# A change to a kernel

A Trainium2 kernel in Tile. Each change is traced through the code before it is run; then its result is given, and at the end why.

## The reference

~~~python
import numpy as np
def setup_inputs():
    B, H, S = (2, 8, 2112)
    max_rel = 16
    return {'logits': np.random.randn(B, H, S, S).astype(np.float32), 'rel_bias': np.random.randn(H, 2 * max_rel + 1).astype(np.float32)}
def reference(logits, rel_bias):
    B, H, S, _ = logits.shape
    max_rel = 16
    pos = np.arange(S)
    rel = pos[:, None] - pos[None, :]
    rel_clipped = np.clip(rel, -max_rel, max_rel) + max_rel
    bias = rel_bias[:, rel_clipped].copy()
    logits = logits + bias[None, :, :, :]
    logits = logits - logits.max(axis=-1, keepdims=True)
    exp = np.exp(logits)
    return (exp / exp.sum(axis=-1, keepdims=True)).astype(np.float32)
import numpy as _np_drawn
_drawn = setup_inputs
def setup_inputs():
    _np_drawn.random.seed(92544728)
    return _drawn()
~~~

## The kernel

This version passes the check below.

~~~python
from contextlib import ExitStack
import concourse.bass as bass
import concourse.tile as tile
from concourse import bass_utils, mybir
from concourse._compat import with_exitstack
FP32 = mybir.dt.float32
I32 = mybir.dt.int32
ACTF = mybir.ActivationFunctionType
ALU = mybir.AluOpType
ENG = mybir.EngineType
@with_exitstack
def kernel_body(
    ctx: ExitStack,
    tc: tile.TileContext,
    logits: bass.AP,
    rel_bias: bass.AP,
    out: bass.AP,
):
    nc = tc.nc
    P = 128
    B, H, S, S2 = logits.shape
    assert S == S2
    MR = 16
    W = 2 * MR + 1
    NB = S // W
    K = H // 2
    assert NB * W == S and 2 * NB == P and H % 2 == 0
    FW = S + W - 1
    BIG = 3.0e38
    NBUF = 4
    SIZES = [6, 5, 6, 5, 6, 5]
    R = max(SIZES)
    assert sum(SIZES) == W
    CH = [(b, sum(SIZES[:i]), r) for b in range(B) for i, r in enumerate(SIZES)]
    NT = len(CH)
    assert NT % NBUF == 0
    io = ctx.enter_context(tc.tile_pool(name="io", bufs=1))
    X = [io.tile([P, R * S], FP32, tag=f"X{b}", name=f"X{b}") for b in range(NBUF)]
    F = io.tile([P, FW], FP32, tag="F", name="F")
    rbP = io.tile([P, H // 2, W], FP32, tag="rbP", name="rbP")
    rbK = io.tile([P, W], FP32, tag="rbK", name="rbK")
    rest = io.tile([P, NB], FP32, tag="rest", name="rest")
    nmax = io.tile([P, NBUF * R], FP32, tag="nmax", name="nmax")
    tot = io.tile([P, NBUF * R], FP32, tag="tot", name="tot")
    rec = io.tile([P, NBUF * R], FP32, tag="rec", name="rec")
    ps = ctx.enter_context(tc.tile_pool(name="ps", bufs=1, space=bass.MemoryType.PSUM))
    Z = ps.tile([P, 512], FP32, tag="Z", name="Z")
    eq, lt, gt = (Z[:, i * NB : (i + 1) * NB] for i in range(3))
    def view(t, offset, dims):
        return bass.AP(tensor=t.tensor, offset=t.offset + offset, ap=[[list(t.ap[0])[0], P]] + dims)
    def rows(t, k, m, s0, n):
        b, j, r = CH[m]
        return bass.AP(
            tensor=t.tensor,
            offset=t.offset + (b * H * S + j + s0) * S + k * (2 * S * S),
            ap=[[W * S, P], [1, n * S]],
        )
    with tc.tile_critical(no_gpsimd_drain=True):
        ld = [nc.alloc_semaphore(f"ld{b}") for b in range(NBUF)]
        st = [nc.alloc_semaphore(f"st{b}") for b in range(NBUF)]
        added = nc.alloc_semaphore("added")
        expd = nc.alloc_semaphore("expd")
        scaled = nc.alloc_semaphore("scaled")
        scaledA = nc.alloc_semaphore("scaledA")
        inv = nc.alloc_semaphore("inv")
        invA = nc.alloc_semaphore("invA")
        rb = nc.alloc_semaphore("rb")
        idx = nc.alloc_semaphore("idx")
        dve = nc.alloc_semaphore("dve")
        def take(eng, sem, n):
            eng.wait_ge(sem, n).then_inc(sem, -n)
        def load(k, m):
            b, r = m % NBUF, CH[m][2]
            nc.sync.dma_start(out=X[b][:, 0 : r * S], in_=rows(logits, k, m, 0, r)).then_inc(ld[b], 16)
        def store(k, m, s0=0, n=None):
            b, n = m % NBUF, n or CH[m][2]
            if s0 < DV:
                take(nc.sync, scaled, DV)
            if s0 + n > DV:
                take(nc.sync, scaledA, s0 + n - DV)
            nc.sync.dma_start(
                out=rows(out, k, m, s0, n), in_=X[b][:, s0 * S : (s0 + n) * S]
            ).then_inc(st[b], 16)
        for m in range(NBUF):
            load(0, m)
        rbB = view(F, 0, [[1, H * W]])
        nc.scalar.dma_start(
            out=rbB,
            in_=bass.AP(tensor=rel_bias.tensor, offset=rel_bias.offset, ap=[[0, P], [1, H * W]]),
        ).then_inc(rb, 16)
        for p0 in (0, NB):
            nc.gpsimd.iota(
                F[p0 : p0 + NB, H * W : H * W + NB], pattern=[[-1, NB]], base=0,
                channel_multiplier=1, allow_small_or_imprecise_dtypes=True,
            ).then_inc(idx, 1)
        v = nc.vector
        done = [0]
        def then(ins):
            done[0] += 1
            ins.then_inc(dve, 1)
        def settle():
            take(v, dve, done[0])
            done[0] = 0
        v.wait_ge(idx, 2)
        iq = F[:, H * W : H * W + NB]
        for m, op in ((eq, ALU.is_equal), (lt, ALU.is_gt), (gt, ALU.is_lt)):
            then(v.tensor_scalar(out=m, in0=iq, scalar1=0.0, scalar2=None, op0=op))
        v.wait_ge(rb, 16)
        for h in range(2):
            p = slice(h * NB, (h + 1) * NB)
            src = bass.AP(tensor=F.tensor, offset=F[p].offset + h * W,
                          ap=[[list(F.ap[0])[0], NB], [2 * W, K], [1, W]])
            then(v.tensor_copy(out=rbP[p], in_=src))
        settle()
        def strip(k):
            then(v.tensor_copy(out=rbK[:, :], in_=rbP[:, bass.ds(k, 1), :]))
            settle()
            low, high = rbK[:, W - 1 : W], rbK[:, 0:1]
            blocks = view(F, MR, [[W, NB], [1, W]])
            then(v.tensor_tensor(out=blocks, in0=view(eq, 0, [[1, NB], [0, W]]),
                                 in1=view(rbK, W - 1, [[0, NB], [-1, W]]), op=ALU.mult))
            then(v.tensor_scalar(out=rest, in0=lt, scalar1=low, scalar2=None, op0=ALU.mult))
            then(v.tensor_copy(out=F[:, 0:MR], in_=low.to_broadcast([P, MR])))
            then(v.tensor_copy(out=F[:, FW - MR : FW], in_=high.to_broadcast([P, MR])))
            settle()
            then(v.scalar_tensor_tensor(out=rest, in0=gt, scalar=high, in1=rest, op0=ALU.mult, op1=ALU.add))
            settle()
            then(v.tensor_tensor(out=blocks, in0=blocks, in1=view(rest, 0, [[1, NB], [0, W]]), op=ALU.add))
            settle()
        def row(m, i):
            return X[m % NBUF][:, i * S : (i + 1) * S]
        def col(t, m, i, n=1):
            c = m % NBUF * R + i
            return t[:, c : c + n]
        DV = 3
        def add(m):
            take(v, ld[m % NBUF], 16)
            j, r = CH[m][1:]
            for i in range(r):
                v.tensor_tensor_reduce(
                    out=row(m, i), in0=row(m, i), in1=F[:, W - 1 - j - i : W - 1 - j - i + S],
                    scale=-1.0, scalar=BIG, op0=ALU.add, op1=ALU.min, accum_out=col(nmax, m, i),
                ).then_inc(added, 1)
        def exps(m):
            for i in range(CH[m][2]):
                take(nc.scalar, added, 1)
                nc.scalar.activation(
                    out=row(m, i), in_=row(m, i), func=ACTF.Exp, scale=-1.0, bias=col(nmax, m, i),
                    accum_out=col(tot, m, i),
                ).then_inc(expd, 1)
        def scale(m):
            r = CH[m][2]
            take(v, expd, r)
            v.reciprocal(out=col(rec, m, 0, r), in_=col(tot, m, 0, r)).then_inc(inv, 1)
            v.wait_ge(inv, 1).then_inc(inv, -1)
            v.sem_inc(invA, 1)
            for i in range(DV):
                v.tensor_scalar_mul(out=row(m, i), in0=row(m, i), scalar1=col(rec, m, i)).then_inc(scaled, 1)
        def scale_rest(m):
            take(nc.scalar, invA, 1)
            for i in range(DV, CH[m][2]):
                nc.scalar.activation(
                    out=row(m, i), in_=row(m, i), func=ACTF.Copy, scale=col(rec, m, i),
                ).then_inc(scaledA, 1)
        with nc.Fori(0, K, 1, engines=[ENG.DVE]) as k:
            strip(k)
            for m in range(NT):
                add(m)
                scale(m)
        with nc.Fori(0, K, 1, engines=[ENG.Activation]):
            for m in range(NT):
                exps(m)
                scale_rest(m)
        def turn(k, first, stop):
            for n in range(first, stop):
                store(k + n // NT, n % NT)
                take(nc.sync, st[(n - 1) % NBUF], 16)
                load(k + (n + 3) // NT, (n + 3) % NT)
        store(0, 0)
        with nc.Fori(0, K - 1, 1, engines=[ENG.SP]) as k:
            turn(k, 1, NT + 1)
        turn(K - 1, 1, NT - 3)
        for m in range(NT - 3, NT - 1):
            store(K - 1, m)
        r = CH[NT - 1][2]
        store(K - 1, NT - 1, 0, DV)
        store(K - 1, NT - 1, DV, r - DV)
        for b in range(NBUF):
            take(nc.sync, st[b], 32 if b == (NT - 1) % NBUF else 16)
_INS = ['logits', 'rel_bias']
_OUTS = [((2, 8, 2112, 2112), 'float32')]
def kernel(**inputs):
    import numpy as _np
    import concourse.bacc as _bacc
    import concourse.tile as _tile
    from concourse import mybir as _mybir
    from concourse.bass_utils import run_bass_kernel_spmd as _run
    nc = _bacc.Bacc("TRN2", target_bir_lowering=False, num_devices=1)
    arrays, args = {}, []
    for name in _INS:
        a = _np.ascontiguousarray(inputs[name])
        if a.dtype.kind in "iu":
            a = a.astype(_np.int64)
        arrays[f"in_{name}_dram"] = a
        args.append(nc.dram_tensor(f"in_{name}_dram", a.shape, _mybir.dt.from_np(a.dtype), kind="ExternalInput").ap())
    for i, (shape, dtype) in enumerate(_OUTS):
        dt = _mybir.dt.from_np(_np.dtype(dtype))
        args.append(nc.dram_tensor(f"out_{i}_dram", shape, dt, kind="ExternalOutput").ap())
    with _tile.TileContext(nc) as tc:
        kernel_body(tc, *args)
    r = _run(nc, [arrays], core_ids=[0])
    got = tuple(r.results[0][f"out_{i}_dram"] for i in range(len(_OUTS)))
    return got[0]
~~~

## The check

Each version is built for the chip and then run in the instruction-level simulator with its race detector on. The run must end, and the outputs must be finite and agree with the reference within bounds. A version can fail by a data race, a semaphore race, a deadlock, NaN or inf, wrong values, a read of memory that it has not written, or a refusal by the build. The simulator fills memory that was never written with NaN and refuses most reads of bytes that still belong to an earlier tile. Tile gives a tile its slot at its first write; tiles of one tag take their slots in the order in which the code first writes them, while other ready work may be reordered; a deadlock over slots is found when the kernel is built. The race detector takes semaphore waits and drains, with what follows from them, as order. Queue order serves between TensorE's matmuls and transposes, except in the row-tile case below; on another engine it does not order a compute instruction's write after an earlier compute instruction's read, whatever the distance. It also counts as data races, when nothing orders them, two engines on one PSUM bank and 32-partition quadrant, reads included; two matmuls from different row tiles of one tiling mode into one bank and quadrant; and two Pool instructions in which different Q7 cores both read or both write the same 16 partitions, the cores being counted from each operand's start partition. A wait on an engine's compute instruction covers its earlier compute instructions. Most reads of SBUF or PSUM bytes last written under another tensor's name are refused, padding included.

## Change 1, to the kernel above

~~~diff
--- before.py
+++ after.py
@@ -65,6 +65,7 @@
         inv = nc.alloc_semaphore("inv")
         invA = nc.alloc_semaphore("invA")
         rb = nc.alloc_semaphore("rb")
+        zero = nc.alloc_semaphore("zero")
         idx = nc.alloc_semaphore("idx")
         dve = nc.alloc_semaphore("dve")
         def take(eng, sem, n):
@@ -83,10 +84,13 @@
             ).then_inc(st[b], 16)
         for m in range(NBUF):
             load(0, m)
-        rbB = view(F, 0, [[1, H * W]])
+        Q = 32
+        step = list(F.ap[0])[0]
+        nc.gpsimd.memset(F[:, 0 : H * W], 0.0).then_inc(zero, 1)
+        nc.scalar.wait_ge(zero, 1)
         nc.scalar.dma_start(
-            out=rbB,
-            in_=bass.AP(tensor=rel_bias.tensor, offset=rel_bias.offset, ap=[[0, P], [1, H * W]]),
+            out=bass.AP(tensor=F.tensor, offset=F.offset, ap=[[Q * step, P // Q], [1, H * W]]),
+            in_=bass.AP(tensor=rel_bias.tensor, offset=rel_bias.offset, ap=[[0, P // Q], [1, H * W]]),
         ).then_inc(rb, 16)
         for p0 in (0, NB):
             nc.gpsimd.iota(
@@ -106,6 +110,8 @@
         for m, op in ((eq, ALU.is_equal), (lt, ALU.is_gt), (gt, ALU.is_lt)):
             then(v.tensor_scalar(out=m, in0=iq, scalar1=0.0, scalar2=None, op0=op))
         v.wait_ge(rb, 16)
+        then(v.stream_shuffle(out=F[:, 0 : H * W], in_=F[:, 0 : H * W], mask=[0] * Q))
+        settle()
         for h in range(2):
             p = slice(h * NB, (h + 1) * NB)
             src = bass.AP(tensor=F.tensor, offset=F[p].offset + h * W,
~~~

### Trace

1. The hunks.
- Hunk 1 allocates semaphore `zero`.
- Hunk 2 removes `rbB`, adds a Pool `memset` of `F[:, 0:264]` that increments `zero`, and adds a ScalarE wait on it. The bias DMA now writes partitions 0, 32, 64, 96 only and still increments `rb` by 16.
- Hunk 3 adds an in-place VectorE `stream_shuffle` on `F[:, 0:264]` with `mask=[0] * 32`, counted on `dve`, then `settle()`.

2. Numbers. W = 33, NB = 64, K = 4, H*W = 264, FW = 2112 + 32 = 2144. The iotas write columns 264..327 of `F`. No tile is added, so space is unchanged. `rbB` had no other use, and no wait is removed.

3. Memset against DMA. Both write `F[0,32,64,96][0:264]`. `memset(...).then_inc(zero, 1)` takes `zero` from 0 to 1. `nc.scalar.wait_ge(zero, 1)` stands before `dma_start` on the issuing queue, so the write after write is ordered. One increment meets one wait, outside any loop, so the semaphore is unambiguous.

4. The DMA destination `[[32*step, 4], [1, 264]]`. Is the partition step in the right dim? The Trainium skill, DMA: Bandwidth & Descriptors, says the descriptor generator takes the partition from dim 0 and mis-addresses when a later dim steps partitions. Here the step of 32 rows sits in dim 0, and the later dim is a run of 264 inside a 2144-element row. The last partition is 96, in bounds. The source `[[0, 4], [1, 264]]` repeats, which is allowed for a source. The four rows each receive all 264 biases. Whether a DMA's dim 0 may step more than one row, the Trainium skill does not say; this stays a small build risk.

5. Who writes what the shuffle reads? Columns 0..263 of all 128 partitions are written under the name `F` by the memset, and four rows again by the DMA. `v.wait_ge(rb, 16)` follows DMA completion, which follows the `zero` wait, which follows the memset. No unwritten byte is read.

6. Shuffle values. The mask has 32 entries, a 32-way permute, all selecting lane 0. Partitions 0..31 take partition 0, 32..63 take 32, 64..95 take 64, 96..127 take 96. Each source row maps onto itself, so the in-place form cannot destroy a source value. Every partition then holds the 264 biases, the same content as the old broadcast. Operands are fp32 in SBUF, both starting at partition 0, legal for VectorE.

7. VectorE neighbours of the shuffle. Before it stand three `tensor_scalar` ops reading `iq` (columns 264..327) and writing `Z`; the shuffle touches columns 0..263 only, so nothing overlaps. `done` is 3, then 4 with the shuffle; `settle()` waits `dve >= 4` and subtracts 4. The two `rbP` copies read `F` after that wait, raise `dve` to 2, and the existing `settle()` returns it to 0. `strip(0)` writes `F` only after that, and trips k = 1, 2, 3 start from `dve` = 0 as before.

8. Pool neighbours of the memset. The Pool queue is now: memset (partitions 0..127), iota 1 (`p0 = 0`, partitions 0..63), iota 2 (`p0 = 64`, partitions 64..127). Does any wait stand on the Pool queue between them? `zero` is waited on by ScalarE only, and `idx` by VectorE only. No Pool wait or drain exists. The Trainium skill, GPSIMD Engine Reference, warns that consecutive Pool instructions are no barrier between Q7 cores.

9. Cores, counted from each operand's start partition.
- Memset, start 0: core c writes partitions 16c..16c+15, so cores 4..7 write 64..127.
- Iota 1, start 0: cores 0..3 write 0..63, the same cores as in the memset. No conflict.
- Iota 2, start 64: cores 0..3 write 64..127. Partitions 64..79 are written by core 4 in the memset and by core 0 in iota 2; 80..95 by cores 5 and 1; 96..111 by 6 and 2; 112..127 by 7 and 3.
The two iotas alone cover disjoint partitions, which is why the original had no such pair.

10. Do the disjoint columns (0..263 against 264..327) close it? The check's rule names two Pool instructions in which different cores both write the same 16 partitions; it sets no condition on bytes. Memset and iota 2 meet it, and step 8 found nothing that orders them on any schedule.

11. The rest. The SP loads, stores and the ScalarE loop are untouched; the ScalarE loop merely starts after `zero` reaches 1, which the memset supplies without waiting on anything, so no cycle forms.

12. Weighing. The strided DMA destination could be refused at build time, but no stated rule makes that certain. Values, semaphores and written bytes close in steps 3, 5, 6 and 7. The unordered memset and second iota match the Q7 rule on every schedule, in the preamble. The forecast is a data race on `F` partitions 64..127, reported at the second iota.

Verdict before the run: it fails with a data race (chance of passing: 10 in 100).

### Result

The version failed with a data race.

~~~text
RaceCondition: Serialization hazard (Pool instruction with Q7 core 4 writing SBUF partitions 64-79 then Pool instruction with Q7 core 0 writing SBUF partitions 64-79): the earlier instruction is Pool instruction #5 and engine Pool is only synchronized with Pool instructions through #4 when the current instruction issues; two Q7 cores both reading, or both writing, the same 16 SBUF partitions at the same time can corrupt data and hang the Pool engine (seen on trn2 hardware). Make the Pool engine wait for the earlier instruction's completion before it issues the current one.
Earlier instruction:
I-79 :  PL Memset out=[dt.float32@F_62_set:[[2144, 128], [1, 264]]] mode=Const constant=0  update:S[zero]++1
Current instruction:
I-83 :  PL Iota out=[dt.float32@F_62_set+137480:[[2144, 64], [1, 64]]] pattern=[[-1, 64]] base=0 channel_multiplier=1  update:S[idx]++1
~~~

## Trying a fix

Step 9 found it: I-79, the memset, is Pool instruction #5, and I-83 is iota 2, whose offset 137480 is 64*2144 + 264. Cores 4 and 0 write partitions 64-79. Pool must wait for `zero` to reach 1 before the iotas.

~~~diff
--- before.py
+++ after.py
@@ -93,4 +93,5 @@
             in_=bass.AP(tensor=rel_bias.tensor, offset=rel_bias.offset, ap=[[0, P // Q], [1, H * W]]),
         ).then_inc(rb, 16)
+        nc.gpsimd.wait_ge(zero, 1)
         for p0 in (0, NB):
             nc.gpsimd.iota(
~~~

The memset raises `zero` before Pool reaches the wait, so the wait ends and both iotas follow the completed memset. The iotas cover disjoint partitions and need no order between them. Nothing lowers `zero`, so ScalarE and Pool can both wait for 1. No cycle forms and space is unchanged. The remaining risk is a fault behind this one, in the 32-row DMA step or the in-place `stream_shuffle`; the counts on `dve` close. Chance of passing: 88 in 100.

The patched version passed the check.

The run confirms that `nc.gpsimd.wait_ge(zero, 1)` clears the race and that nothing else fails; the patched version was not run on a chip. It cures the fault and keeps the whole change, but it also orders the first iota after the memset. "Pool must wait" "before the iotas" is too strong: a wait before the second iota alone gives the missing order. "The memset raises `zero` before Pool reaches the wait" is not assured: Pool may reach it first and be held.

## Why change 1 failed

The deciding rule comes from the check and the message: two Pool instructions may not, unordered, have different Q7 cores both read or both write the same 16 partitions; here both write. It goes by partition, so disjoint columns do not help. Before the change the two iotas were the only Pool instructions in the printed kernel, and they cover disjoint partitions.

The message reports corruption and hangs on trn2; this kernel was not run on a chip.

The trace in hindsight. Steps 8 to 10 decided it, and they hold: no Pool wait, different cores on the same partitions, and disjoint columns set aside.

The patched version keeps the strided DMA destination and the in-place shuffle. Its pass settles the build doubt of steps 4 and 12, and it confirms the values of step 6 in the simulator only. Step 6 rested on an assumed meaning of `mask`, namely a permute within each 32 partitions. The warning cited in step 8 concerns reads after another core's write; the write-write rule comes from the check.

To carry over. When a change adds a Pool instruction, list the Q7 core that reads and the one that writes each 16 partitions, counted from each operand's start partition, for it and for every other Pool instruction that no drain or wait on the earlier one's completion orders against it. Disjoint columns do not clear a pair in which different cores both read or both write the same partitions.
